# A change to a kernel

A Trainium2 kernel in raw Bass. Each change is traced through the code before it is run; then its result is given, and at the end why.

## The inputs

From the reference program:

~~~python
D_MODEL = 1024
BATCH = 1
SEQ = 256
DEPTH = 2
CHUNK = 64
SB_BLOCK = 128
EPS = 1e-6
GLA_HEADS = 4
GLA_HEAD_K = 64
GLA_HEAD_V = 128
GLA_DK = GLA_HEADS * GLA_HEAD_K
GLA_DV = GLA_HEADS * GLA_HEAD_V
GLA_GATE_RANK = 16
GLA_GATE_NORMALIZER = 16.0
SB_HEADS = 8
SB_HEAD_DIM = 64
SB_D = SB_HEADS * SB_HEAD_DIM
MIX_WIDTH = GLA_DV + SB_D
IN_WIDTH = 2 * GLA_DK + 2 * GLA_DV + GLA_GATE_RANK + 3 * SB_D
CONV_WIDTH = 31
D_FF = -(-8 * D_MODEL // (3 * 256)) * 256
N_EVEN = (DEPTH + 1) // 2
N_ODD = DEPTH // 2
DEPTH_2 = 1
RET_HEADS = 4
RET_QK_DIM = 256
RET_V_DIM = 256
RET_QK = RET_HEADS * RET_QK_DIM
RET_V = RET_HEADS * RET_V_DIM
POOL_WINDOWS = (2, 4, 8, 16)
POOL_GROUPS = 4
POOL_GROUP_DIM = 256
POOL_WIDTH = POOL_GROUPS * POOL_GROUP_DIM
N_BRANCH = 2
IN_WIDTH_2 = 2 * RET_QK + 2 * RET_V + POOL_WIDTH + N_BRANCH * D_MODEL
D_FF_2 = 2816
ROPE_BASE = 10000.0
NORM_EPS = 1e-6
FFN_RES_WEIGHT = 0.5
_drawn_inputs = setup_inputs
def setup_inputs(seed=0):
    out = dict(first_inputs(seed))
    for name, value in second_inputs(seed + 1).items():
        if name != "x":
            out[name + "_2"] = value
    return out
def setup_inputs(seed=0):
    import zlib
    import numpy as np
    out = dict(_drawn_inputs(seed))
    spreads = {}
    factors = {'hy_sb_q_norm': 4.607,
     'hy_sb_k_norm': 5.044,
     'cv_b_pw1': 5.343,
     'cv_ln_b': 5.667,
     'cv_b_pw2': 3.514,
     'norm_ffn1_2': 8.0,
     'norm_mix_2': 5.706,
     'gate_bias_2': 8.0,
     'pool_scale_2': 25.351,
     'norm_ffn2_2': 29.088,
     'norm_final_2': 8.269}
    for name, (base, spread) in spreads.items():
        noise = np.random.default_rng([zlib.crc32(name.encode()), seed]).standard_normal(out[name].shape)
        drawn = base * np.exp(spread * noise) if base else spread * noise
        out[name] = __import__('jax').numpy.asarray(drawn.astype(out[name].dtype))
    for name, factor in factors.items():
        out[name] = (out[name] * factor).astype(out[name].dtype)
    return out
~~~

## The kernel

This version passes the check below. Parts that the changes do not touch are left out, as marked.

~~~python
from contextlib import ExitStack
import concourse.bass as bass
from concourse import mybir
P = 128
D = 1024
T = 256
FC = 11
UC = 2048
R = 4
S = 4
F32 = mybir.dt.float32
F32R = mybir.dt.float32r
# ... lines 13 to 34 left out
    def up(self, name, *key, by=1):
        n = self.made[name] = self.made.get(name, 0) + by
        if key:
            assert self.counting or self.value[name, key] == n
            self.value[name, key] = n
        return self.sem(name), by
    def at(self, name, *key):
        name, key = self.same.get((name, key), (name, key))
        if self.counting:
            return self.sem(name), self.value.get((name, key), 1)
        return self.sem(name), self.value[name, key]
# ... lines 46 to 49 left out
class Banks:
    def __init__(self, signals):
        self.s, self.of, self.before = signals, {}, {}
# ... lines 53 to 55 left out
    def take(self, b, *key):
        self.of[key], self.before[key] = b, self.uses[b]
        self.uses[b] += 1
        return b
    def take_turn(self, *key):
        self.turn ^= 1
        return self.take(6 + self.turn, *key)
    def room(self, *key):
        return self.s.sem(f"empty{self.of[key]}"), self.before[key]
    def full(self, *key):
        return self.s.up(f"full{self.of[key]}", *key)
    def filled(self, *key):
        return self.s.at(f"full{self.of[key]}", *key)
    def empty(self, *key):
        name = f"empty{self.of[key]}"
        self.s.value[name, key] = self.before[key] + 1
        return self.s.sem(name), 1
    def emptied(self, *key):
        return self.s.at(f"empty{self.of[key]}", *key)
class Waits:
    def __init__(self, engine):
        self.engine, self.met = engine, {}
    def wait_ge(self, sem, value):
        if self.met.get(sem.name, 0) < value:
            self.met[sem.name] = value
            self.engine.wait_ge(sem, value)
class Count:
# ... lines 83 to 85 left out
    tensor_reduce = tensor_copy = bn_stats = bn_aggr = memset = preload_act_table_set = dma_start = wait_ge = then_inc = made
def build(nc, xin, wst, wg, wg2, cst, par, brow, cosin, rmask, pmat, dft, w_dw, b_dw, out):
    NU = wst.shape[0]
    assert NU == sum(UNITS.values())
    with ExitStack() as ctx:
        def sb(name, shape, dt=F32):
            return ctx.enter_context(nc.sbuf_tensor(name, shape, dt))
        sig = Signals(nc, ctx)
        banks = Banks(sig)
        raw = sb("raw", [P, R, UC])
        whi = sb("whi", [P, S, UC], F32R)
        wlo = sb("wlo", [P, S, UC], F32R)
        xh = sb("xh", [P, 8, T], F32R)
        xl = sb("xl", [P, 8, T], F32R)
        yh = sb("yh", [P, 8, T], F32R)
        yl = sb("yl", [P, 8, T], F32R)
        h = sb("h", [P, 2, D])
        kc = sb("kc", [P, NKW])
        pr = sb("pr", [P, PARW])
        st = sb("st", [P, 96])
        sil = sb("sil", [P, 2, T])
# ... lines 107 to 112 stand in the diff
        two = sb("two", [P, 2, 256], F32R)
        rb, dgr = sts[0][:, 0, :], sts[1][:, 0, :]
        rstd, ss = st[:, 0:2], st[:, 2:4]
        junk = AR[:, 13056:14080]
        def const(name, n=P):
            return kc[:, NK[name]:NK[name] + n]
        def parm(name, k=0, n=1):
            return pr[:, PAR[name] + k:PAR[name] + k + n]
        def ar(start, *shape):
            return cut(AR, start, shape)
        def fr(start, *shape):
# ... lines 124 to 134 left out
        def tcols(t):
            return slice(P * t, P * t + P)
# ... lines 137 to 145 left out
        def hi(e, q, v):
            if v < NU:
                q.wait_ge(*sig.at("raw%d" % (v % R), v))
                if v >= S:
                    q.wait_ge(*sig.at("used", v - S))
                e.copy(whi[:, v % S, :], raw[:, v % R, :]).then_inc(*sig.up("hi", v))
        def lo(e, q, v):
            if v < NU:
                q.wait_ge(*sig.at("hi", v))
                if v >= S:
                    q.wait_ge(*sig.at("used", v - S))
                e.tensor_tensor(wlo[:, v % S, :], raw[:, v % R, :], whi[:, v % S, :].bitcast(F32),
                                ALU.subtract).then_inc(*sig.up("lo", v))
# ... lines 159 to 164 left out
        def lo_piece(e, q, v, n, k):
            s, cols = piece(v, n, k)
            q.wait_ge(*sig.at("hi_piece", v, k))
            e.tensor_tensor(wlo[:, s, cols], raw[:, s, cols], whi[:, s, cols].bitcast(F32),
                            ALU.subtract).then_inc(*sig.up("lo_piece", v, k))
            if k == n - 1:
                sig.alias("lo", (v,), "lo_piece", (v, k))
        def mm3(e, o, ah, al, bh, bl, start, stop, skip=False):
            e.matmul(o, ah, bh, start=start, stop=False, skip_group_check=skip)
            e.matmul(o, ah, bl, start=False, stop=False, skip_group_check=skip)
            return e.matmul(o, al, bh, start=False, stop=stop, skip_group_check=skip)
        def mm(e, o, a, b, start=True, stop=True, skip=False):
            return e.matmul(o, a, b, start=start, stop=stop, skip_group_check=skip)
# ... lines 178 to 185 left out
        def turn_x(e, q, name, after, t, half, src=None, to="x", ready=None):
            b = banks.take_turn(to, name, t, half)
            q.wait_ge(*banks.room(to, name, t, half))
            q.wait_ge(*(ready or h_at(after, t, half)))
            src = h[:, t, :] if src is None else src
            for i in range(4):
                k = 4 * half + i
                last = tr(e, ps[b][:, 128 * i:128 * i + 128], src[:, 128 * k:128 * k + 128])
            last.then_inc(*banks.full(to, name, t, half))
        def quarter(e, q, key, u, t, j, b, lh, ll, ready):
            if j == 0:
                banks.take(b, key, t)
                q.wait_ge(*banks.room(key, t))
            q.wait_ge(*ready(t, j))
            for k in range(4):
# ... lines 201 to 203 left out
                last = mm3(e, ps[b][:, :], lh[:, kk, tcols(t)], ll[:, kk, tcols(t)], whi[:, s, 512 * k:512 * k + 512],
                           wlo[:, s, 512 * k:512 * k + 512], kk == 0, kk == 7)
            if j == 1:
                last.then_inc(*banks.full(key, t))
                if t == 1:
                    sig.alias("used", (u + 1,), f"full{b}", (key, t))
            elif t == 1:
# ... lines 211 to 213 left out
        def chunk(e, q, key, u, ready, bank=(4, 5), lh=xh, ll=xl):
# ... lines 215 to 217 left out
        def out_part(e, q, stage, u, t, k0, lh, ll, acc, first=False, last=False):
            q.wait_ge(*lo_at(u))
            if first:
                for half in range(2):
                    banks.take(acc[half], "acc", stage, t, half)
                    q.wait_ge(*banks.room("acc", stage, t, half))
            for k in range(2):
                kk = k0 + k
                for half in range(2):
                    c = 1024 * k + 512 * half
                    end = mm3(e, ps[acc[half]][:, :], lh[:, kk, tcols(t)], ll[:, kk, tcols(t)],
                              whi[:, u % S, c:c + 512], wlo[:, u % S, c:c + 512], first and k == 0, last and k == 1)
            if last:
                end.then_inc(*banks.full("acc", stage, t, 1))
                if t == 1:
                    sig.alias("used", (u,), f"full{acc[1]}", ("acc", stage, t, 1))
            elif t == 1:
                end.then_inc(*sig.up("used", u))
        ACC = ((0, 1), (2, 3))
        def norm_act(e, q, name, after, t, x_free=None):
# ... lines 238 to 240 left out
        def norm_half_act(e, q, name, t, half, x_free=None):
# ... lines 242 to 245 left out
            for i in range(4):
                k = 4 * half + i
                last = e.activation(xh[:, k, tcols(t)], ps[b][:, 128 * i:128 * i + 128], ACT.Copy, bias=0.0,
# ... lines 249 to 257 left out
        def norm_half_dve(e, q, name, t, half):
            q.wait_ge(*sig.at("xh", name, t, half))
            b = banks.of["x", name, t, half]
            for i in range(4):
                k = 4 * half + i
                last = e.scalar_tensor_tensor(out=xl[:, k, tcols(t)], in0=ps[b][:, 128 * i:128 * i + 128],
                                              scalar=parm(name, k), in1=xh[:, k, tcols(t)].bitcast(F32), op0=ALU.mult,
                                              op1=ALU.subtract)
# ... lines 266 to 279 left out
        def residual(e, q, stage, before, t, acc, scale=None):
# ... lines 281 to 290 left out
        def split_turned_act(e, q, to, name, t, half, dh, gain=None, y_free=None):
# ... lines 292 to 295 left out
            if gain is None:
                a = e.activation(dh[:, 4 * half:4 * half + 4, tcols(t)],
                                 ps[b][:, :].rearrange("p (k c) -> p k c", k=4), ACT.Copy, bias=0.0, scale=1.0)
            else:
                for i in range(4):
                    a = e.activation(dh[:, 4 * half + i, tcols(t)], ps[b][:, 128 * i:128 * i + 128], ACT.Copy, bias=0.0,
                                     scale=gain)
            a.then_inc(*sig.up("turned_hi", to, name, t, half))
        def split_turned_dve(e, q, to, name, t, half, dh, dl, gain=None):
            q.wait_ge(*sig.at("turned_hi", to, name, t, half))
            b = banks.of[to, name, t, half]
            if gain is None:
                at = (slice(None), slice(4 * half, 4 * half + 4), tcols(t))
                d = e.tensor_tensor(dl[at], ps[b][:, :].rearrange("p (k c) -> p k c", k=4), dh[at].bitcast(F32),
                                    ALU.subtract)
            else:
                for i in range(4):
                    at = (slice(None), 4 * half + i, tcols(t))
                    d = e.scalar_tensor_tensor(out=dl[at], in0=ps[b][:, 128 * i:128 * i + 128], scalar=gain,
                                               in1=dh[at].bitcast(F32), op0=ALU.mult, op1=ALU.subtract)
# ... lines 316 to 322 left out
        def tensor_turned(e, q, f, u, j, half, b, key):
            if j == 0:
                banks.take(b, *key)
                q.wait_ge(*banks.room(*key))
            q.wait_ge(*lo_at(u))
            for m in range(2):
                for k in range(4):
                    c = 512 * k + 256 * half + P * m
                    last = mm3(e, ps[b][:, 256 * m:256 * m + 256], whi[:, u % S, c:c + P], wlo[:, u % S, c:c + P],
                               xh[:, 4 * j + k, :], xl[:, 4 * j + k, :], j == 0 and k == 0 and m == 0, j == 1 and k == 3,
                               skip=True)
            if j == 1:
                last.then_inc(*banks.full(*key))
                if half == 1:
                    sig.alias("used", (u,), f"full{b}", key)
            elif half == 1:
                last.then_inc(*sig.up("used", u))
        def tensor_ffn(e, q, f):
# ... lines 341 to 350 left out
            for j in range(1, FC):
                u = ff_in(u0, j)
                tensor_turned(e, q, f, u, 0, 0, 4, ("gate", f, j))
                if j == 1:
                    b = banks.take_turn("hid", f)
                    q.wait_ge(*banks.room("hid", f))
# ... lines 357 to 360 left out
                    last.then_inc(*banks.full("hid", f))
                tensor_turned(e, q, f, u, 0, 1, 5, ("up", f, j))
                if j == 1:
                    b = banks.take_turn("rb", f)
                    q.wait_ge(*banks.room("rb", f))
                    q.wait_ge(*sig.at("rb_diag", f))
                    mm(e, ps[b][:, 0:T], const("ones"), dgr).then_inc(*banks.full("rb", f))
                tensor_turned(e, q, f, u + 1, 1, 0, 4, ("gate", f, j))
                tensor_turned(e, q, f, u + 1, 1, 1, 5, ("up", f, j))
# ... lines 370 to 431 left out
        def vector_ffn(e, q, f):
# ... lines 433 to 442 left out
            for t in range(2):
                q.wait_ge(*sig.at("rstd", f, t))
                d = e.tensor_scalar(dgr[:, tcols(t)], ident, rstd[:, t:t + 1], 1.0, ALU.mult, ALU.mult)
            d.then_inc(*sig.up("rb_diag", f))
            for j in range(1, FC):
                u = ff_in(u0, j)
                if j == 1:
                    q.wait_ge(*sig.at("yh", f, 0))
                    e.tensor_tensor(yl[:, 0:2, :], halves(banks.of["hid", f]), yh[:, 0:2, :].bitcast(F32),
                                    ALU.subtract).then_inc(*banks.empty("hid", f))
# ... lines 453 to 459 left out
                e.tensor_tensor(hid[:, :, :], halves(5), sil[:, :, :], ALU.mult).then_inc(*banks.empty("up", f, j))
                q.wait_ge(*sig.at("yh", f, j))
                k0 = 2 * (j % 4)
                e.tensor_tensor(yl[:, k0:k0 + 2, :], hid[:, :, :], yh[:, k0:k0 + 2, :].bitcast(F32),
                                ALU.subtract).then_inc(*sig.up("yl", f, j))
# ... lines 465 to 498 left out
        wgh, wgl = two[:, 0, 0:256], two[:, 1, 0:256]
# ... lines 500 to 508 left out
        def tensor_heads(e, q, name, t):
            b = banks.take_turn("turned", name, t)
            q.wait_ge(*banks.room("turned", name, t))
# ... lines 512 to 514 left out
            last.then_inc(*banks.full("turned", name, t))
# ... lines 516 to 539 left out
        def scalar_heads_turned(e, q, name, t):
# ... lines 541 to 543 left out
            e.activation(HEADS[name][0][:, :, tcols(t)],
# ... lines 545 to 550 left out
        def tensor_gate_rank(e, q):
            b = banks.take_turn("glT")
            q.wait_ge(*banks.room("glT"))
            q.wait_ge(*sig.at("wg_lo", 0))
            q.wait_ge(*sig.at("wg_pad", 0))
            for k in range(8):
                last = mm3(e, ps[b][:, 0:256], wgh[:, 16 * k:16 * k + P], wgl[:, 16 * k:16 * k + P], xh[:, k, :],
                           xl[:, k, :], k == 0, k == 7)
            last.then_inc(*banks.full("glT"))
# ... lines 560 to 563 left out
        def tensor_gate_log(e, q):
            b = banks.take_turn("gate_log")
            q.wait_ge(*banks.room("gate_log"))
            q.wait_ge(*banks.emptied("glT"))
            q.wait_ge(*sig.at("ld_wg2", 0))
            for t in range(2):
                last = mm(e, ps[b][:, 256 * t:256 * t + 256], glT[:, tcols(t)], wg2s)
            last.then_inc(*banks.full("gate_log"))
# ... lines 572 to 589 left out
        def vector_gate_done(e, q):
            q.wait_ge(*sig.at("gate_ln", 0))
            e.scalar_tensor_tensor(out=la2, in0=la2, scalar=0.0, in1=e1, op0=ALU.min,
                                   op1=ALU.subtract).then_inc(*sig.up("log_a", 0))
        def tensor_decays(e, q):
            b = banks.take_turn("rest")
            q.wait_ge(*banks.room("rest"))
# ... lines 597 to 599 left out
            last.then_inc(*banks.full("rest"))
            b = banks.take_turn("decay")
            q.wait_ge(*banks.room("decay"))
# ... lines 603 to 606 left out
            last.then_inc(*banks.full("decay"))
# ... lines 608 to 616 left out
        def tensor_z_scores(e, q, i):
            pr0, j = 64 * (i % 2), i // 2
            kT, qT = skT[pr0:pr0 + 64, j, :], sqT[pr0:pr0 + 64, j, :]
            banks.take(0, "z", i)
            q.wait_ge(*banks.room("z", i))
# ... lines 622 to 625 left out
            mm(e, ps[0][:, 256:384], kT[:, 128:256], qT[:, 128:256]).then_inc(*banks.full("z", i))
# ... lines 627 to 638 left out
        def vector_z_scores(e, q, i):
# ... lines 640 to 642 left out
            e.scalar_tensor_tensor(out=ls, in0=z, scalar=0.0, in1=w, op0=ALU.min, op1=ALU.subtract).then_inc(*sig.up("v"))
# ... lines 644 to 646 left out
            e.tensor_tensor(kp, ls, z, ALU.subtract).then_inc(*banks.empty("z", i))
# ... lines 648 to 650 left out
        def tensor_z_between(e, q, i):
            kp, bt = zbufs[i % 2][1], ps[1]
            banks.take(1, "between", i)
            q.wait_ge(*banks.room("between", i))
            q.wait_ge(*sig.at("z_keep", i))
            mm(e, bt[:, 0:256], const("later"), kp[:, 0:256], start=True, stop=False, skip=True)
            mm(e, bt[:, 128:256], const("ones"), kp[:, 256:384], start=False, stop=False, skip=True)
            mm(e, bt[:, 256:384], const("later"), kp[:, 256:384], start=False, stop=True,
               skip=True).then_inc(*banks.full("between", i))
# ... lines 660 to 671 left out
        def tensor_z_values(e, q, i):
            w = zbufs[i % 2][2]
            bk, c0, rows = 2 + i // 4, 256 * (i // 2 % 2), slice(64 * (i % 2), 64 * (i % 2) + 64)
            if i % 4 == 0:
                banks.take(bk, "sb", i // 4)
                q.wait_ge(*banks.room("sb", i // 4))
# ... lines 678 to 681 left out
            mm(e, ps[bk][rows, c0:c0 + 256], svn[:, 0, hc], w[:, 0:256], start=True, stop=False, skip=True)
            mm(e, ps[bk][rows, c0 + 128:c0 + 256], svn[:, 1, hc], w[:, 256:384], start=False, stop=True,
               skip=True).then_inc(*(banks.full("sb", i // 4) if i % 4 == 3 else sig.up("z_read", i)))
# ... lines 685 to 688 left out
        def vector_z_values(e, q, g):
            ks = slice(4 + 2 * g, 6 + 2 * g)
            q.wait_ge(*sig.at("sb_hi", g))
            e.tensor_tensor(yl[:, ks, :], halves(2 + g), yh[:, ks, :].bitcast(F32),
                            ALU.subtract).then_inc(*banks.empty("sb", g))
        def tensor_turn_q(e, q):
            b = banks.take_turn("gqT")
            q.wait_ge(*banks.room("gqT"))
# ... lines 697 to 702 left out
            last.then_inc(*banks.full("gqT"))
# ... lines 704 to 713 left out
        def tensor_state(e, q, n):
            t, c = divmod(n, 2)
            rows = slice(64 * c, 64 * c + 64)
            b = banks.take_turn("update", n)
            q.wait_ge(*banks.room("update", n))
            q.wait_ge(*sig.at("keys", 0))
            q.wait_ge(*banks.emptied("gv", t))
            for j in range(2):
                last = mm(e, ps[b][:, 256 * j:256 * j + 256], gqn[rows, t, 256 + P * j:256 + P * j + P],
                          gvn[rows, t, 256 * j:256 * j + 256])
            last.then_inc(*banks.full("update", n))
# ... lines 725 to 746 left out
        def tensor_queried(e, q, n):
            t, c = divmod(n, 2)
            rows = slice(64 * c, 64 * c + 64)
            b = banks.take_turn("queried", n)
            q.wait_ge(*banks.room("queried", n))
            q.wait_ge(*banks.emptied("update", n))
            q.wait_ge(*banks.emptied("gqT"))
            for j in range(2):
                last = mm(e, ps[b][rows, 256 * j:256 * j + 256], gqT[:, j, 64 * n:64 * n + 64], sts[n % 2][:, j, :])
            last.then_inc(*banks.full("queried", n))
        def scalar_queried(e, q, n):
            t, c = divmod(n, 2)
            rows = slice(64 * c, 64 * c + 64)
            q.wait_ge(*banks.filled("queried", n))
            e.activation(mixn[rows, t, 0:512], ps[banks.of["queried", n]][rows, :], ACT.Copy, bias=0.0,
# ... lines 762 to 959 left out
        def vector_hybrid(e, q):
# ... lines 961 to 976 left out
            e.tensor_tensor(wgl[:, 0:128], wgr, wgh[:, 0:128].bitcast(F32), ALU.subtract).then_inc(*sig.up("wg_lo", 0))
# ... lines 978 to 1052 left out
        CH = ((0, 512), (512, 256), (768, 256))
        bp1 = ar(0, 2048)
        glu = ar(2048, 2, 512)
        spec = ar(3072, 3, 1024)
        act = ar(3072, 8, T)
        bp2 = ar(6144, 1024)
        wk, wk_raw = fr(13056, 1024), ar(3072, 1024)
        prod = ar(6144, 3, 512)
        xn = ar(6144, 2, 1024)
        ek = fr(12736, 320)
        fh, fl = (fr(8192 + 640 * n, 2, 320) for n in range(2))
# ... lines 1064 to 1069 stand in the diff
        KS = (128, 128, 65)
        def scalar_prepare(e, q, j):
            if j == 3:
                q.wait_ge(*sig.at("ld_w_dw", 0))
                e.copy(wk[0:96, :], wk_raw[0:96, :]).then_inc(*sig.up("wk_hi", 0))
                q.wait_ge(*sig.at("ld_dft", 0))
                e.copy(ek[0:96, :], e_raw[0:96, :]).then_inc(*sig.up("ek_hi", 0))
            if j == 4:
                e.copy(fh.rearrange("p t c -> p (t c)"), f_raw).then_inc(*sig.up("fh", 0))
            if j == 5:
                e.copy(gh.rearrange("p t c -> p (t c)"), g_raw).then_inc(*sig.up("gh", 0))
# ... lines 1081 to 1087 left out
        def vector_prepare(e, q, j):
            if j == 3:
                q.wait_ge(*sig.at("wk_hi", 0))
                e.tensor_tensor(wk[32:64, :], wk_raw[32:64, :], wk[32:64, :].bitcast(F32),
                                ALU.subtract).then_inc(*sig.up("wk_lo", 0))
                q.wait_ge(*sig.at("ek_hi", 0))
                e.tensor_tensor(ek[64:96, :], e_raw[64:96, :], ek[64:96, :].bitcast(F32),
                                ALU.subtract).then_inc(*sig.up("ek_lo", 0))
            if j == 4:
                q.wait_ge(*sig.at("fh", 0))
                e.tensor_tensor(fl.rearrange("p t c -> p (t c)"), f_raw, fh.rearrange("p t c -> p (t c)").bitcast(F32),
                                ALU.subtract).then_inc(*sig.up("fl", 0))
            if j == 5:
                q.wait_ge(*sig.at("gh", 0))
                e.tensor_tensor(gl.rearrange("p t c -> p (t c)"), g_raw, gh.rearrange("p t c -> p (t c)").bitcast(F32),
                                ALU.subtract).then_inc(*sig.up("gl", 0))
        def tensor_prepare(e, q, j):
            if 5 <= j < 8:
                m = j - 5
                q.wait_ge(*sig.at("wk_lo", 0))
                q.wait_ge(*sig.at("ek_lo", 0))
                for half in range(2):
                    b = banks.take_turn("spec", m, half)
                    q.wait_ge(*banks.room("spec", m, half))
# ... lines 1112 to 1127 stand in the diff
        def scalar_glu(e, q, j, t):
            q.wait_ge(*banks.emptied("pw1", j, t))
            e.activation(glu[:, t, 256:512], glu[:, t, 256:512], ACT.Sigmoid, bias=0.0,
                         scale=1.0).then_inc(*sig.up("glu_sig", j, t))
            q.wait_ge(*sig.at("glu_out", j, t))
            q.wait_ge(*sig.at("y_free", "ffn0"))
            e.copy(uh[:, t, 256 * j:256 * j + 256], glu[:, t, 0:256]).then_inc(*sig.up("u_hi", j, t))
        def freq_at(c, m):
            if c == 0:
                b, c0, group = (6, 7, 3)[m], 0, m
            else:
                b, c0, group = (None, (6, 7), (4, 5))[c][m // 2], 256 * (m % 2), m // 2
            return b, c0, group
        def tensor_forward(e, q, c):
            at, n = CH[c]
            for t in range(2):
                for j in range(at // 256, (at + n) // 256):
                    q.wait_ge(*sig.at("u_lo", j, t))
                for m in range(3):
                    b, c0, group = freq_at(c, m)
                    first = m == 0 or freq_at(c, m - 1)[2] != group
                    if t == 0 and first:
                        banks.take(b, "freq", c, group)
                        q.wait_ge(*banks.room("freq", c, group))
                        q.wait_ge(*sig.at("fl", 0))
                    f0, w = MS[m]
                    last = mm3(e, ps[b][0:w, c0:c0 + n], fh[:, t, f0:f0 + w], fl[:, t, f0:f0 + w],
                               uh[:, t, at:at + n], ul[:, t, at:at + n], t == 0 and first, t == 1, skip=True)
                    if t == 1 and (m == 2 or freq_at(c, m + 1)[2] != group):
                        last.then_inc(*banks.full("freq", c, group))
        def vector_products(e, q, c):
            at, n = CH[c]
            (bc, cc, gc), (bs, cs_, gs), (b3, c3, g3) = (freq_at(c, m) for m in range(3))
            re, other, im = (prod[:, k, 0:n] for k in (0, 1, 2))
            kr, ki, k3 = spec[:, 0, at:at + n], spec[:, 1, at:at + n], spec[0:64, 2, at:at + n]
            fr, fi = ps[bc][:, cc:cc + n], ps[bs][:, cs_:cs_ + n]
            for half in range(2):
                for t in range(2):
                    q.wait_ge(*sig.at("h_bias", t, half))
            for m in range(3):
                for half in range(2):
                    q.wait_ge(*banks.emptied("spec", m, half))
            q.wait_ge(*banks.filled("freq", c, gc))
            e.tensor_tensor(re, fr, kr, ALU.mult).then_inc(*sig.up("v"))
            q.wait_ge(*banks.filled("freq", c, gs))
            e.tensor_tensor(other, fi, ki, ALU.mult).then_inc(*sig.up("v"))
            q.wait_ge(*sig.last("v"))
            e.tensor_tensor(re, re, other, ALU.subtract).then_inc(*sig.up("real", c))
            d = e.tensor_tensor(im, fr, ki, ALU.mult)
            d.then_inc(*(sig.up("v") if gc == gs else banks.empty("freq", c, gc)))
            q.wait_ge(*sig.at("real", c))
            e.tensor_tensor(other, fi, kr, ALU.mult).then_inc(*banks.empty("freq", c, gs))
            q.wait_ge(*(sig.last("v") if gc == gs else banks.emptied("freq", c, gc)))
            q.wait_ge(*banks.emptied("freq", c, gs))
            e.tensor_tensor(im, im, other, ALU.add).then_inc(*sig.up("imag", c))
            q.wait_ge(*banks.filled("freq", c, g3))
# ... lines 1184 to 1193 stand in the diff
                q.wait_ge(*(sig.at("real", c), sig.at("imag", c), banks.emptied("freq", c, freq_at(c, 2)[2]))[m])
                if m == 2:
                    q.wait_ge(*sig.at("ld_b_dw", 0))
# ... lines 1197 to 1203 stand in the diff
            for m in range(3):
                hi_, lo_, src = freq_part(c, m)
                q.wait_ge(*sig.at("freq_hi", c, m))
                e.tensor_tensor(lo_, src, hi_.bitcast(F32), ALU.subtract).then_inc(*sig.up("freq_lo", c, m))
        def tensor_inverse(e, q, c):
            at, n = CH[c]
            for t in range(2):
                b = 2 * t + at // 512
                if c < 2:
                    banks.take(b, "conv", t, at // 512)
                    q.wait_ge(*banks.room("conv", t, at // 512))
                for m in range(3):
                    q.wait_ge(*sig.at("freq_lo", c, m))
                    h_, l_, _ = freq_part(c, m)
                    rows = slice(0, KS[m])
                    last = mm3(e, ps[b][:, at % 512:at % 512 + n], gh[rows, m, tcols(t)], gl[rows, m, tcols(t)], h_, l_,
                               m == 0 and c < 2, m == 2, skip=True)
                last.then_inc(*(sig.up("conv_part", t) if c == 1 else banks.full("conv", t, at // 512)))
        def vector_stats(e, q, t, part):
            b = 2 * t + part // 2
            q.wait_ge(*(sig.at("conv_part", t) if part == 2 else banks.filled("conv", t, part // 2)))
            e.bn_stats(bn[:, t, 6 * part:6 * part + 6], ps[b][:, 256 * (part % 2):256 * (part % 2) + 256]).then_inc(
                *sig.up("bn", t, part))
        def vector_moments(e, q, t):
            for part in range(4):
                q.wait_ge(*sig.at("bn", t, part))
            e.bn_aggr(mv[:, 2 * t:2 * t + 2], bn[:, t, :]).then_inc(*sig.up("v"))
            q.wait_ge(*sig.last("v"))
            e.tensor_scalar(mv[:, 2 * t + 1:2 * t + 2], mv[:, 2 * t + 1:2 * t + 2], EPS, None,
                            ALU.add).then_inc(*sig.up("ln_var", t))
        def vector_normed(e, q, t):
            q.wait_ge(*sig.at("ln_rstd", t))
            q.wait_ge(*sig.at("freq_lo", 2, 1))
            for half in range(2):
                e.tensor_scalar(xn[:, t, 512 * half:512 * half + 512], ps[2 * t + half][:, :], mv[:, 2 * t:2 * t + 1],
                                mv[:, 2 * t + 1:2 * t + 2], ALU.subtract, ALU.mult).then_inc(*banks.empty("conv", t, half))
        def tensor_normed(e, q, t, half):
            b = (6, 4)[t] + half
            banks.take(b, "normed", t, half)
            q.wait_ge(*banks.room("normed", t, half))
            q.wait_ge(*banks.emptied("conv", t, half))
            for i in range(4):
                k = 4 * half + i
                last = tr(e, ps[b][:, P * i:P * i + P], xn[:, t, P * k:P * k + P])
            last.then_inc(*banks.full("normed", t, half))
        def scalar_silu(e, q, t):
            for half in range(2):
                b = (6, 4)[t] + half
                q.wait_ge(*banks.filled("normed", t, half))
                q.wait_ge(*sig.at("freq_lo", 2, 2))
                for i in range(4):
                    c = 4 * half + i
                    d = e.activation(act[:, c, tcols(t)], ps[b][:, P * i:P * i + P], ACT.Silu, scale=parm("ln_g", c),
                                     bias=parm("ln_b", c))
                    if i == 3:
                        d.then_inc(*banks.empty("normed", t, half))
                        q.wait_ge(*banks.emptied("normed", t, half))
                    elif i == 1:
                        d.then_inc(*sig.up("a"))
                        q.wait_ge(*sig.last("a"))
                    if i % 2:
                        for g in range(2):
                            q.wait_ge(*banks.filled("freq", 2, g))
                        w = (slice(None), slice(c - 1, c + 1), tcols(t))
                        e.copy(yh[w], act[w]).then_inc(*sig.up("act_hi", t, c))
        def vector_remainders(e, q, t):
            for c in range(1, 8, 2):
                w = (slice(None), slice(c - 1, c + 1), tcols(t))
                q.wait_ge(*sig.at("act_hi", t, c))
                e.tensor_tensor(yl[w], act[w], yh[w].bitcast(F32), ALU.subtract).then_inc(*sig.up("act_lo", t, c))
        def tensor_conv(e, q):
            x = x_of("mix1")
            for j in range(4):
                u = U["pw1"] + 2 * j
                for t in range(2):
                    banks.take(4 + t, "pw1", j, t)
                    for i in range(2):
                        if i == 0:
                            q.wait_ge(*banks.room("pw1", j, t))
                        q.wait_ge(*x(t, i))
                        q.wait_ge(*lo_at(u + i))
                        s = (u + i) % S
                        for k in range(4):
                            kk = 4 * i + k
                            last = mm3(e, ps[4 + t][:, :], xh[:, kk, tcols(t)], xl[:, kk, tcols(t)],
                                       whi[:, s, 512 * k:512 * k + 512], wlo[:, s, 512 * k:512 * k + 512], kk == 0, kk == 7)
                        if i == 1:
                            last.then_inc(*banks.full("pw1", j, t))
                        elif t == 1:
                            last.then_inc(*sig.up("used", u))
# ... lines 1294 to 1309 stand in the diff
            u = U["pw2"]
            q.wait_ge(*sig.at("act_lo", 0, 1))
            out_part(e, q, "cv", u, 0, 0, yh, yl, ACC[0], first=True)
            tensor_normed(e, q, 1, 0)
            tensor_normed(e, q, 1, 1)
            q.wait_ge(*sig.at("act_lo", 0, 3))
            out_part(e, q, "cv", u + 1, 0, 2, yh, yl, ACC[0])
            q.wait_ge(*sig.at("act_lo", 1, 1))
            out_part(e, q, "cv", u, 1, 0, yh, yl, ACC[1], first=True)
            q.wait_ge(*sig.at("act_lo", 1, 3))
            out_part(e, q, "cv", u + 1, 1, 2, yh, yl, ACC[1])
# ... lines 1321 to 1323 left out
            out_part(e, q, "cv", u + 3, 0, 6, yh, yl, ACC[0], last=True)
            q.wait_ge(*sig.at("act_lo", 1, 5))
            out_part(e, q, "cv", u + 2, 1, 4, yh, yl, ACC[1])
            for half in range(2):
                turn_x(e, q, "ffn1", "cv", 0, half)
            q.wait_ge(*sig.at("act_lo", 1, 7))
            out_part(e, q, "cv", u + 3, 1, 6, yh, yl, ACC[1], last=True)
            sig.alias("y_free", ("mix1",), "full3", ("acc", "cv", 1, 1))
        def scalar_conv(e, q):
            u = U["pw1"]
            norm_act(e, q, "mix1", "ffn0", 1)
# ... lines 1335 to 1346 stand in the diff
            for t in range(2):
                scalar_silu(e, q, t)
            u = U["pw2"]
            hi(e, q, u + 4)
            hi(e, q, u + 5)
            norm_act(e, q, "ffn1", "cv", 0, sig.at("x_free", "mix1"))
            hi(e, q, u + 6)
        def vector_conv(e, q):
# ... lines 1355 to 1384 stand in the diff
            lo(e, q, u + 11)
            u = U["pw2"]
            lo(e, q, u + 4)
            lo(e, q, u + 5)
            residual(e, q, "cv", "bp2", 0, ACC[0])
            norm_dve(e, q, "ffn1", 0)
            residual(e, q, "cv", "bp2", 1, ACC[1])
            lo(e, q, u + 6)
        def gpsimd_conv(e, q):
            norm_pool(e, q, "mix1", 1)
# ... lines 1395 to 1402 left out
            for t in range(2):
                q.wait_ge(*sig.at("ln_var", t))
                root(e, q, mv[:, 2 * t + 1:2 * t + 2], 1, "ln_rstd", t)
# ... lines 1406 to 1423 left out
        def tensor_pooled(e, q, g):
            b = banks.take_turn("pooled", g)
            q.wait_ge(*banks.room("pooled", g))
# ... lines 1427 to 1429 left out
            for c in (2 * g, 2 * g + 1):
                o = 256 * (c % 2)
                cols = slice(P * c, P * c + P)
                mm(e, ps[b][:, o:o + 256], vn[:, 0, cols], pm[:, g, 0:256], start=c % 2 == 0, stop=False, skip=True)
                last = mm(e, ps[b][:, o + 128:o + 256], vn[:, 1, cols], pm[:, g, 256:384], start=False, stop=True, skip=True)
            last.then_inc(*banks.full("pooled", g))
# ... lines 1436 to 1440 left out
        def vector_pooled(e, q, g):
            q.wait_ge(*sig.at("pooled_hi", g))
            e.tensor_tensor(yl[:, 2 * g:2 * g + 2, :], halves(banks.of["pooled", g]),
                            yh[:, 2 * g:2 * g + 2, :].bitcast(F32), ALU.subtract).then_inc(*banks.empty("pooled", g))
# ... lines 1445 to 1486 left out
        def vector_pool_out(e, q):
            for g in range(4):
                q.wait_ge(*sig.at("pool_hi", g))
                for k in (2 * g, 2 * g + 1):
                    d = e.scalar_tensor_tensor(out=yl[:, k, :], in0=ps[g][:, 256 * (k % 2):256 * (k % 2) + 256],
                                               scalar=parm("pool", k), in1=yh[:, k, :].bitcast(F32), op0=ALU.mult,
                                               op1=ALU.subtract)
                d.then_inc(*banks.empty("pw", g))
        def vector_rotary(e, q, key, before, t):
# ... lines 1496 to 1512 left out
            e.tensor_tensor(o[:, :, 0, :], o[:, :, 0, :], w, ALU.subtract).then_inc(*sig.up("v"))
# ... lines 1514 to 1518 left out
        def tensor_rotary_turn(e, q, key, t):
            b = banks.take_turn("rot", key, t)
            q.wait_ge(*banks.room("rot", key, t))
# ... lines 1522 to 1524 left out
            last.then_inc(*banks.full("rot", key, t))
        def scalar_rotary_turn(e, q, key, t):
# ... lines 1527 to 1529 left out
            e.activation((qT if key[0] == "q" else kT)[:, :, tcols(t)],
                         ps[banks.of["rot", key, t]][:, :].rearrange("p (k c) -> p k c", k=4), ACT.Copy, bias=0.0,
                         scale=1.0).then_inc(*banks.empty("rot", key, t))
        def tensor_ret_scores(e, q, i):
            hh, b = 2 * (i % 2), i % 2
            banks.take(b, "sc", i)
            q.wait_ge(*banks.room("sc", i))
# ... lines 1537 to 1543 left out
            last.then_inc(*banks.full("sc", i))
# ... lines 1545 to 1552 left out
        def tensor_ret_values(e, q, i):
            vc = slice(256 * i, 256 * i + 256)
            s, c0 = sc[i % 2], 256 * (i % 2)
            if i % 2 == 0:
                for t in range(2):
                    banks.take(2 + t, "pv", t, i // 2)
                    q.wait_ge(*banks.room("pv", t, i // 2))
                    q.wait_ge(*banks.emptied(f"v{i // 2}", t))
            q.wait_ge(*banks.emptied("sc", i))
            mm(e, ps[2][:, c0:c0 + 256], s[:, 0:128], vn[:, 0, vc])
            mm(e, ps[3][:, c0:c0 + 256], s[:, 128:256], vn[:, 0, vc], start=True, stop=False)
            mm(e, ps[3][:, c0:c0 + 256], s[:, 256:384], vn[:, 1, vc], start=False,
               stop=True).then_inc(*(banks.full("pv", 1, i // 2) if i % 2 else sig.up("pv", i)))
# ... lines 1566 to 1601 left out
        def tensor_ret(e, q):
# ... lines 1603 to 1625 left out
            for g in range(4):
                banks.take(g, "pw", g)
                q.wait_ge(*banks.room("pw", g))
                q.wait_ge(*banks.emptied("pooled", g))
                for dd in range(2):
                    for cc in range(2):
                        c = 512 * g + 256 * cc + P * dd
                        last = mm3(e, ps[g][:, 256 * dd:256 * dd + 256], whi[:, u % S, c:c + P], wlo[:, u % S, c:c + P],
                                   yh[:, 2 * g + cc, :], yl[:, 2 * g + cc, :], cc == 0, cc == 1)
                last.then_inc(*banks.full("pw", g))
# ... lines 1636 to 1882 left out
        def sync_program(e, q):
            def load(dst, src, name, key=0):
                e.dma_start(dst, src).then_inc(*sig.up(name, key, by=16))
# ... lines 1886 to 1990 left out
    half = 128
# ... lines 1992 to 2039 left out
def layout(i):
# ... lines 2041 to 2086 left out
    def rows(x):
        return np.broadcast_to(x.reshape(1, -1), (128, x.size))
    return {
        "x": i["x"].reshape(2, 128, 1024), "w": np.stack(seq),
        "wg": col["glr"].reshape(8, 128, 16).transpose(1, 0, 2).reshape(128, 128), "wg2": i["hy_w_gate2"][0],
        "cst": cst, "par": par, "b_gate": rows(i["hy_b_gate"][0]),
        "b_pw1": rows(i["cv_b_pw1"][0].reshape(2, 4, 256).transpose(1, 0, 2)),
        "b_pw2": rows(i["cv_b_pw2"][0]), "gate_bias": rows(i["gate_bias_2"][0]),
        "norm_final": rows(i["norm_final_2"]), "cosin": cosin, "rmask": rmask, "pmat": pmat,
# ... lines 2096 to 2114 left out
~~~

## The check

Each version is built for the chip and then run in the instruction-level simulator with its race detector on. The run must end, and the outputs must be finite and agree with the reference within bounds. A version can fail by a data race, a semaphore race, a deadlock, NaN or inf, wrong values, a read of memory that it has not written, or a refusal by the build. The simulator fills memory that was never written with NaN and refuses most reads of bytes that still belong to an earlier tile.

## Change 1, to the kernel above

~~~diff
--- before.py
+++ after.py
@@ -107,6 +107,7 @@
         hid = sb("hid", [P, 2, T])
         AR = sb("AR", [P, 14080])
         FR = nc.alloc_sbuf_tensor_at("FR", [P, 5888], F32R, offset=nc.sbuf_base - 4 * 14080 + 4 * 8192)
+        SH = nc.alloc_sbuf_tensor_at("SH", [P, 4, 256], F32R, offset=nc.sbuf_base - 4 * 14080 - 4 * 1024)
         ps = [ctx.enter_context(nc.psum_tensor(f"ps{i}", [P, 512], F32)) for i in range(8)]
         nhalf = sb("nhalf", [P, 16])
         sts = [sb(f"state{n}", [P, 2, 256]) for n in range(2)]
@@ -1064,6 +1065,7 @@
         gh, gl = (fr(9472 + 768 * n, 3, T) for n in range(2))
         f_raw, g_raw, e_raw = ar(11008, 640), ar(11648, 768), ar(12416, 320)
         sh, sl = (fr(11008 + 1536 * n, 3, 512) for n in range(2))
+        second = ((SH[:, 0, :], SH[:, 1, :]), (SH[:, 2, :], SH[:, 3, :]), (two[:, 0, :], two[:, 1, :]))
         uh, ul = (y[:, :, :].rearrange("p (t k) c -> p t (k c)", t=2) for y in (yh, yl))
         bn, mv = st[:, 32:80].rearrange("p (t c) -> p t c", t=2), st[:, 80:84]
         MS = ((0, 128), (128, 128), (256, 64))
@@ -1112,16 +1114,20 @@
                     f0, n = MS[m]
                     mm(e, ps[b][0:n, :], ek[0:96, f0:f0 + n],
                        wk[0:96, 512 * half:512 * half + 512]).then_inc(*banks.full("spec", m, half))
-        def vector_glu(e, q, j, t):
+        def vector_glu_sum(e, q, j, t):
             q.wait_ge(*banks.filled("pw1", j, t))
+            if j:
+                q.wait_ge(*sig.at("u_lo", j - 1, t))
             q.wait_ge(*sig.at("ld_bp1", 0))
             q.wait_ge(*sig.at("rstd", "mix1", t))
             e.scalar_tensor_tensor(out=glu[:, t, :], in0=ps[4 + t][:, :], scalar=rstd[:, t:t + 1],
                                    in1=bp1[:, 512 * j:512 * j + 512], op0=ALU.mult,
                                    op1=ALU.add).then_inc(*banks.empty("pw1", j, t))
+        def vector_glu_product(e, q, j, t):
             q.wait_ge(*sig.at("glu_sig", j, t))
             e.tensor_tensor(glu[:, t, 0:256], glu[:, t, 0:256], glu[:, t, 256:512],
                             ALU.mult).then_inc(*sig.up("glu_out", j, t))
+        def vector_glu_low(e, q, j, t):
             q.wait_ge(*sig.at("u_hi", j, t))
             e.tensor_tensor(ul[:, t, 256 * j:256 * j + 256], glu[:, t, 0:256],
                             uh[:, t, 256 * j:256 * j + 256].bitcast(F32), ALU.subtract).then_inc(*sig.up("u_lo", j, t))
@@ -1184,10 +1190,11 @@
             e.tensor_tensor(k3, ps[b3][0:64, c3:c3 + n], k3, ALU.mult).then_inc(*banks.empty("freq", c, g3))
         def freq_part(c, m):
             at, n = CH[c]
-            c0 = 256 if c == 2 else 0
             src = (prod[:, 0, 0:n], prod[:, 2, 0:n], spec[0:65, 2, at:at + n])[m]
             rows = slice(0, KS[m])
-            return sh[rows, m, c0:c0 + n], sl[rows, m, c0:c0 + n], src
+            if c == 1:
+                return second[m][0][rows, :], second[m][1][rows, :], src
+            return sh[rows, m, 0:n], sl[rows, m, 0:n], src
         def scalar_freq(e, q, c):
             for m in range(3):
                 hi_, _, src = freq_part(c, m)
@@ -1197,7 +1204,7 @@
                 if c == 0:
                     q.wait_ge(*sig.at("fl", 0))
                     q.wait_ge(*sig.at("gl", 0))
-                else:
+                elif c == 2:
                     q.wait_ge(*banks.filled("conv", 1, 0))
                 e.copy(hi_, src).then_inc(*sig.up("freq_hi", c, m))
         def vector_freq(e, q, c):
@@ -1294,16 +1301,14 @@
                         if j == 0 and t == 0 and i == 0:
                             for half in range(2):
                                 turn_x(e, q, "mix1", "ffn0", 1, half)
-                    if j == 2 and t == 0:
-                        tensor_forward(e, q, 0)
-                    if j == 3 and t == 0:
-                        q.wait_ge(*sig.at("gl", 0))
-                        tensor_inverse(e, q, 0)
-                        tensor_forward(e, q, 1)
+                        if j >= 2 and t == 1 and i == 0:
+                            tensor_forward(e, q, j - 2)
                 sig.alias("used", (u + 1,), "full5", ("pw1", j, 1))
             sig.alias("x_free", ("mix1",), "full5", ("pw1", 3, 1))
+            q.wait_ge(*sig.at("gl", 0))
+            tensor_inverse(e, q, 0)
+            tensor_forward(e, q, 2)
             tensor_inverse(e, q, 1)
-            tensor_forward(e, q, 2)
             tensor_inverse(e, q, 2)
             tensor_normed(e, q, 0, 0)
             tensor_normed(e, q, 0, 1)
@@ -1335,12 +1340,15 @@
             hi(e, q, u + 3)
             for j in range(4):
                 scalar_glu(e, q, j, 0)
-                if j == 2:
+                hi(e, q, u + 2 * j + 4)
+                if j < 2:
+                    scalar_glu(e, q, j, 1)
+                elif j == 2:
+                    scalar_glu(e, q, 2, 1)
                     scalar_freq(e, q, 0)
-                if j == 3:
+                else:
                     scalar_freq(e, q, 1)
-                hi(e, q, u + 2 * j + 4)
-                scalar_glu(e, q, j, 1)
+                    scalar_glu(e, q, 3, 1)
                 hi(e, q, u + 2 * j + 5)
             scalar_freq(e, q, 2)
             e.preload_act_table_set("silu_and_others")
@@ -1355,30 +1363,48 @@
             u = U["pw1"]
             norm_dve(e, q, "mix1", 1)
             lo(e, q, u + 3)
-            for j in range(3):
-                vector_glu(e, q, j, 0)
-                if j == 2:
-                    vector_products(e, q, 0)
-                    vector_freq(e, q, 0)
+            for j in range(2):
+                vector_glu_sum(e, q, j, 0)
+                if j:
+                    vector_glu_low(e, q, j - 1, 1)
+                vector_glu_product(e, q, j, 0)
+                if j:
+                    lo(e, q, u + 2 * j + 3)
+                vector_glu_sum(e, q, j, 1)
+                vector_glu_low(e, q, j, 0)
+                vector_glu_product(e, q, j, 1)
                 lo(e, q, u + 2 * j + 4)
-                vector_glu(e, q, j, 1)
-                lo(e, q, u + 2 * j + 5)
-            vector_glu(e, q, 3, 0)
+            vector_glu_sum(e, q, 2, 0)
+            vector_glu_low(e, q, 1, 1)
+            vector_glu_product(e, q, 2, 0)
+            lo(e, q, u + 7)
+            vector_glu_sum(e, q, 2, 1)
+            vector_glu_low(e, q, 2, 0)
+            vector_glu_product(e, q, 2, 1)
+            vector_products(e, q, 0)
+            vector_glu_low(e, q, 2, 1)
+            vector_freq(e, q, 0)
+            vector_glu_sum(e, q, 3, 0)
+            lo(e, q, u + 8)
+            vector_glu_product(e, q, 3, 0)
+            vector_products(e, q, 1)
+            vector_glu_low(e, q, 3, 0)
+            vector_glu_sum(e, q, 3, 1)
+            vector_freq(e, q, 1)
+            vector_glu_product(e, q, 3, 1)
+            vector_glu_low(e, q, 3, 1)
             for t in range(2):
                 vector_stats(e, q, t, 0)
                 vector_stats(e, q, t, 1)
-            vector_products(e, q, 1)
-            vector_freq(e, q, 1)
-            vector_glu(e, q, 3, 1)
-            for t in range(2):
-                vector_stats(e, q, t, 2)
             vector_products(e, q, 2)
             vector_freq(e, q, 2)
             for t in range(2):
+                vector_stats(e, q, t, 2)
+            for t in range(2):
                 vector_stats(e, q, t, 3)
                 vector_moments(e, q, t)
-            vector_normed(e, q, 0)
-            vector_normed(e, q, 1)
+                vector_normed(e, q, t)
+            lo(e, q, u + 9)
             vector_remainders(e, q, 0)
             lo(e, q, u + 10)
             vector_remainders(e, q, 1)
~~~

### Trace

1. Hunks in order.
 - An alias `SH` of [P,4,256] F32R is placed 4096 bytes below `AR`.
 - `second` names SH and `two` as operands for c=1.
 - `vector_glu` is split into sum, product and low, with a new wait on `u_lo`.
 - `freq_part` puts c=1 in `second` and c=2 at columns 0:n of `sh`/`sl`.
 - `scalar_freq` keeps the `conv` wait for c=2 only.
 - `tensor_conv` moves the forward and inverse calls.
 - `scalar_conv` reorders its hi and freq calls.
 - `vector_conv` is rewritten: glu pieces interleaved, `vector_stats(e, q, t, 2)` moved after `vector_freq(e, q, 2)`, `vector_normed` moved into the loop, `lo(u + 9)` moved late.

2. SH placement. `AR` is 14080 floats and ends at `sbuf_base`. FR ends at 4*(8192+5888) = 4*14080, so that alias does not extend past AR. SH covers the 4096 bytes before AR. `hid` is 2*256*4 = 2048 bytes, and `sil` before it is the same, so SH is exactly `sil` plus `hid`. Are those idle here? Their printed users are the ffn functions. ffn0's last `hid` read signals `yl`, then come the matmuls, the residual and `x`, all before pw1. `scalar_freq(1)` waits on `real`, downstream of pw1. ffn1 writes them only after matmuls that follow `tensor_inverse(1)` in the tensor queue. Closed on the printed lines.

3. `two` as c=1, m=2 storage. Its printed users are `wgh`/`wgl` of the hybrid stage, read by `tensor_gate_rank`. The conv stage starts from ffn0's residual. Rows 0:65 by 256 columns fit `[P, 2, 256]`, and n is 256 for c=1. The types are F32R written by copy and subtract, like `sh`. No conflict appears.

4. c=2 at `sh[..., 0:256]` overwrites c=0's data. Are the readers finished? `elif c == 2: q.wait_ge(*banks.filled("conv", 1, 0))`. In `tensor_inverse(0)`, at=0, so t=1 increments full of `("conv", 1, 0)` after its last m. `sl` is written after `freq_hi`, which follows that wait. Closed. For c=1 the wait is gone, and so is its need, since SH and `two` are not `sh`.

5. glu slots. `sum(1,0)` overwrites `glu[:,0,:]`; it waits on `u_lo(0,0)`, issued earlier in `vector_glu_low(e, q, j, 0)` of trip 0. `sum(1,1)` waits on `u_lo(0,1)`, issued before it in trip 1. `sum(2,t)` follows `low(1,t)`, and `sum(3,t)` follows `low(2,t)`. Each `low` waits on `u_hi`, so scalar has finished reading. The increments keep the order (0,0),(0,1),...,(3,1), so key values stay monotone.

6. Deadlock, early trips. `forward(0)` now sits inside pw1 (2,1) after i=0. It needs `u_lo(1,1)`; vector issues that after `sum(2,0)`, which needs pw1 (2,0), already complete in tensor order. `hi(u+8)` needs `used(u+4)`, raised before `forward(0)`. `lo(u+7)` follows `product(2,0)` and needs `used(u+3)`, which is full5 of pw1 (1,1). No cycle.

7. Deadlock, last trip. `forward(1)` in pw1 (3,1) needs `low(2,1)`, after `products(0)`, which needs `forward(0)`. Banks 6 and 7 are emptied by `products(0)`. Vector's `products(1)` precedes `sum(3,1)`, and tensor's `forward(1)` precedes the end of pw1 (3,1). Scalar does `freq(1)` before `glu(3,1)`, matching vector's `freq(1)` before `product(3,1)`. `forward(2)` takes banks 4 and 5, emptied by `sum(3,0)` and `sum(3,1)`. `inverse(1)` needs bank 3, emptied by `products(0)`. `hi(u+11)` needs full5 of (3,1). All progress.

8. `prod` reuse. `products(1)` follows `freq(0)`, and `products(2)` follows `freq(1)`, on vector. Each `vector_freq` waits on `freq_hi`, so scalar's reads are over. Closed for scalar's reads.

9. The moved stats. `vector_stats(t, 2)` uses b = 2t + 1, reads `ps[b][:, 0:256]`, and waits only on `sig.at("conv_part", t)`, raised by `tensor_inverse(1)`. `tensor_inverse(2)` has at=768, so b = 2t + 768//512 = 2t + 1: the same bank, columns 256:512. For c=2 it skips `take` and `room`; its only waits are `freq_lo(2, m)`. Can the two overlap? Before the change, vector issued `stats(0,2)` and `stats(1,2)` ahead of `products(2)` and `freq(2)`, so on the strict-FIFO vector queue `freq_lo(2, m)` came after the reads. Now the order is `vector_freq(e, q, 2)`, then `vector_stats(e, q, t, 2)`.

10. Following it: `freq_lo(2,0)` releases the first inverse matmuls for t=0, writing ps1 columns 256:512 on 128 partitions. Vector finishes `freq_lo(2,2)` and issues bn_stats on ps1 columns 0:256, its wait long met. The m=2 matmuls of t=0 start on that same `freq_lo(2,2)`. Nothing makes tensor wait for `bn(t,2)`, and bn_stats does not wait for full of `("conv", t, 1)`. The same holds for ps3 at t=1. The Trainium skill's PSUM page states that a TensorE write and a VectorE read of one bank and quadrant collide even at disjoint columns, with no arbitration in hardware. So this is an unordered bank conflict, with overlap nearly forced because both sides start from the same signal.

11. The rest. `vector_normed(t)` waits on `ln_rstd` and `freq_lo(2,1)`; its banks were filled before `stats(t,3)`. `lo(u+9)` late delays only pw2's second unit; `out_part(u)` uses u+8, whose `lo` is earlier. `normed(0)` takes 6 and 7 after freq 1, and `normed(1)` takes 4 and 5 after freq 2. These close.

12. Weighing. Slots, waits and deadlock traces close; the single open item is the `stats(t, 2)` read against the `inverse(2)` write in banks 1 and 3. The values read are stable bytes, so a detector that compared only bytes would let it through. With bank conflicts counted as races, a data race report is the forecast, first at ps1.

Verdict before the run: it fails with a data race (chance of passing: 24 in 100).

### Result

The version failed with a data race.

~~~text
PsumBankConflict: PSUM bank conflict (core 0): DVE READ(ps1) and the earlier PE WRITE(ps1) both use PSUM bank 1, partitions 0-31, and nothing orders them: the earlier instruction is PE instruction #2132 and engine DVE is only synchronized with PE instructions through #2120.
Prior Instruction I-2848 :  PE Matmult out=[dt.float32@ps1_set+256:[[512, 128], [1, 256]]] in=[dt.float32r@FR_49_set+2816:[[5888, 128], [1, 256]], dt.float32r@FR_49_set+2048:[[5888, 128], [1, 128]]] start_tensor_calc=False stop_tensor_calc=False tile_size=(128, 128) tile_position=(0, 0) 
Current Instruction I-10403 : DVE BNStats wait:S[conv_part]>=1 out=[dt.float32@st_set+44:[[96, 128], [1, 6]]] in=[dt.float32@ps1_set:[[512, 128], [1, 256]]]  update:S[bn]++1
~~~

## Trying a fix

Steps 9 and 10 found this fault. The DVE BNStats writing st+44 is `vector_stats(e, q, 0, 2)` on ps1; the PE Matmult I-2848 at ps1+256 is from `tensor_inverse(2)`. Reading before `freq_lo(2, 0)` restores the order, for ps3 as well.

~~~diff
--- before.py
+++ after.py
@@ -1398,7 +1398,7 @@
                 vector_stats(e, q, t, 1)
             vector_products(e, q, 2)
+            for t in range(2):
+                vector_stats(e, q, t, 2)
             vector_freq(e, q, 2)
-            for t in range(2):
-                vector_stats(e, q, t, 2)
             for t in range(2):
                 vector_stats(e, q, t, 3)
~~~

Both part 2 reads now precede every `freq_lo(2, m)` in the vector queue, and `tensor_inverse(2)` writes banks 1 and 3 only after those increments. No cycle arises: `conv_part` comes from `tensor_inverse(1)`, which needs `freq_lo(1, m)`, issued earlier, and bank room already emptied. No count changes. The remaining risk is a hidden later fault around `vector_normed` in the loop, the late `lo(u + 9)` or a load on left-out lines; the printed waits there close. Chance of passing: 88 in 100.

The patched version passed the check.

The pass confirms that the order on banks 1 and 3 was the fault that stopped the check, and that no second one lay behind it there; the patched version was not run on a chip. The patch cures the overlap, giving up the later place of the part 2 reads: all of `vector_freq(e, q, 2)` now waits behind both. A wait on `sig.at("bn", t, 2)` in `tensor_inverse` for c = 2 would order the two as well (not run).

## Why change 1 failed

The deciding rule is from the Trainium skill's PSUM page: a TensorE write and a VectorE read in one bank and quadrant at the same time collide even at disjoint columns. Before the change, `vector_stats(e, q, t, 2)` stood ahead of `vector_freq(e, q, 2)` in the vector queue, so `freq_lo` also implied that the reads were over.

On a chip. When they overlap, the chip raises an error and the values read can be wrong; an overlap is likely with the m = 2 matmuls released just before BNStats (not run).

The trace in hindsight. The forecast before the run was right, and steps 9 and 10 decided it.

Step 11 is false in "delays only pw2's second unit": `lo(e, q, u + 9)` stands ahead of `vector_remainders(e, q, 0)` on the FIFO vector queue, so it can delay those too, and with them `act_lo` for the first unit. It adds no cycle on the printed lines.

Steps 2 and 3 rest partly on left-out users of `sil`, `hid` and `two`. The patched version keeps those aliases and passed, which supports both. The failing result also settles the doubt in step 12 about bank conflicts counting as races.

To carry over. When a PSUM read moves past an instruction whose semaphore releases later matmuls, check whether those matmuls write the same bank and quadrant, even at other columns, and whether any wait still orders them after the read.
